# A change to a kernel

A Trainium2 kernel in raw Bass. Each change is traced through the code before it is run; then its result is given, and at the end why.

## The inputs

From the reference program:

~~~python
D_MODEL = 1024
BATCH = 1
SEQ = 256
DEPTH = 2
CHUNK = 64
N_MIXERS = 2
N_CONV_LAYERS = (DEPTH + 1) // 2
N_MLA_LAYERS = DEPTH // 2
D_FF = 2816
FFN_RES_WEIGHT = 0.5
CONV_WIDTH = 31
N_HEADS = 8
QK_NOPE = 128
QK_ROPE = 64
V_HEAD = 128
Q_LORA = 512
KV_LORA = 256
ROPE_THETA = 10000.0
Q_BLOCK = 128
RMS_EPS = 1e-6
POS_OFFSET_MAX = 65536
DEPTH_2 = 1
GRID_W = 64
CTX_LEN = 256
HG_HEADS = 4
HG_DK = 128
HG_DV = 128
HG_KEY = HG_HEADS * HG_DK
HG_VAL = HG_HEADS * HG_DV
HG_CHUNK = 64
ATT_HEADS = 8
ATT_KV_HEADS = 2
ATT_HEAD_DIM = 64
ATT_GROUPS = ATT_HEADS // ATT_KV_HEADS
ATT_Q = ATT_HEADS * ATT_HEAD_DIM
ATT_KV = ATT_KV_HEADS * ATT_HEAD_DIM
ROPE_AXIS_DIM = ATT_HEAD_DIM // 2
N_EXPERTS = 16
EC_CAPACITY_FACTOR = 2
EXPERT_FF = 1024
IN_SPLITS = (HG_KEY, HG_KEY, HG_KEY, HG_VAL, HG_VAL, ATT_Q, ATT_KV, ATT_KV, D_MODEL, D_MODEL)
IN_COLS = 3 * HG_KEY + 2 * HG_VAL + ATT_Q + 2 * ATT_KV + 2 * D_MODEL
N_MOD = 6
NORM_EPS = 1e-6
_drawn_inputs = setup_inputs
def setup_inputs(seed=0):
    out = dict(first_inputs(seed))
    for name, value in second_inputs(seed + 1).items():
        if name != "x":
            out[name + "_2"] = value
    return out
def setup_inputs(seed=0):
    import zlib
    import numpy as np
    out = dict(_drawn_inputs(seed))
    spreads = {}
    factors = {'ffn_norm1': 4.048,
     'mix_norm': 3.57,
     'ffn_norm2': 4.658,
     'conv_norm': 3.602,
     'mla_q_norm': 8.0,
     'mla_kv_norm': 8.0,
     'ctx_2': 4.542,
     'b_mod_2': 3.941,
     'norm2_g_2': 3.02,
     'hg_norm_g_2': 4.694,
     'q_norm_g_2': 8.0,
     'k_norm_g_2': 8.0}
    for name, (base, spread) in spreads.items():
        noise = np.random.default_rng([zlib.crc32(name.encode()), seed]).standard_normal(out[name].shape)
        drawn = base * np.exp(spread * noise) if base else spread * noise
        out[name] = __import__('jax').numpy.asarray(drawn.astype(out[name].dtype))
    for name, factor in factors.items():
        out[name] = (out[name] * factor).astype(out[name].dtype)
    return out
~~~

## The kernel

This version passes the check below. Parts that the changes do not touch are left out, as marked.

~~~python
from contextlib import ExitStack
import numpy as np
# ... lines 3 to 8 stand in the diff
ALU = mybir.AluOpType
ACT = mybir.ActivationFunctionType
AX_X = mybir.AxisListType.X
P = 128
D = 1024
KD = D // P
T = 256
TT = T // P
FF = 2816
EPS = 1e-6
SLOTS = 6
SLOT = 2048
FF_CHUNK = 256
FF_STEPS = FF // FF_CHUNK
CONV_W = 31
# ... lines 24 to 28 left out
N_MOD = 6
HG_HEADS = 4
ATT_HEADS, ATT_HD, ATT_KV = 8, 64, 2
ATT_SCALE = ATT_HD ** -0.5
EXPERTS, CAP, EFF = 16, 32, 1024
# ... lines 34 to 46 stand in the diff
ROWS_B = {"c_2": 0, "c_ctx_2": 8, "b_mod_2": 16, "norm1_g_2": 64, "norm2_g_2": 72, "hg_lb_logits_2": 80,
          "hg_norm_g_2": 96, "final_norm_g_2": 100}
N_ROWS_B = 108
CONST = {}
def constant_table():
# ... lines 52 to 81 left out
    at = 0
# ... lines 83 to 98 left out
def build(nc, x, positions, ffn_norm1, ffn1_w1, ffn1_w3, ffn1_w2, mix_norm, ffn_norm2, ffn2_w1, ffn2_w3, ffn2_w2,
# ... lines 100 to 111 left out
    with ExitStack() as ctx:
        def sb(name, shape, dt=F32):
            return ctx.enter_context(nc.sbuf_tensor(name, shape, dt))
        sems = {}
        def sem(name):
            if name not in sems:
                sems[name] = ctx.enter_context(nc.semaphore(name))
            return sems[name]
        ps = ctx.enter_context(nc.psum_tensor("banks", [P, 8, 512], F32))
        def banks(first, n):
            return ps[:, first:first + n, :].rearrange("p b c -> p (b c)")
        ring = sb("ring", [P, SLOTS, SLOT])
        h = sb("h", [P, KD, T])
        xn = sb("xn", [P, KD, 2 * T])
        squares = sb("squares", [P, KD, 2 * T])
# ... lines 127 to 131 left out
        vec_b = sb("vec_b", [P, N_ROWS_B])
        qk_gain = sb("qk_gain", [P, 2])
        w_dw = sb("w_dw", [P, KD, CONV_W])
        mod = sb("mod", [P, N_MOD * KD, 2])
        gain_mod = sb("gain_mod", [P, 3, KD])
        tok = sb("tok", [P, TT, D])
        silu_gate = sb("silu_gate", [P, 2, 512])
        hidden = sb("hidden", [P, 2, 2, T])
# ... lines 140 to 142 left out
        zero_w = sb("zero_w", [P, 512], BF16)
        eps_col = sb("eps_col", [P, 1])
        lb_tmp = sb("lb_tmp", [P, 3, 2, HG_HEADS])
        floor = sb("floor", [P, 2, 2, HG_HEADS])
# ... lines 147 to 153 stand in the diff
        ident, ones = const("ident"), const("ones")
        class Region:
            def __init__(self):
                self.at = 0
            def take(self, *shape, rows=P):
                n = int(np.prod(shape))
                view = arena[0:rows, self.at:self.at + n]
                self.at += n
                assert self.at <= ARENA, self.at
                names = [f"d{i}" for i in range(len(shape))]
                if len(shape) > 1:
                    sizes = dict(zip(names, shape))
                    view = view.rearrange(f"p ({' '.join(names)}) -> p {' '.join(names)}", **sizes)
# ... lines 167 to 177 stand in the diff
        rope_in, rope_a, rope_b = r2.take(5, T), r2.take(5, T), r2.take(5, T)
        v_tok, o_mla = r2.take(TT, MLA_HEADS, VH), r2.take(MLA_HEADS, T)
        mla_p, mla_pt = r2.take(2, 384), r2.take(2, 3, P)
        cos_t, sin_t, ang, turns, pos_f = (r2.take(T) for _ in range(5))
        r3 = Region()
        hg_q = r3.take(HG_HEADS, T)
# ... lines 184 to 215 left out
        half_g, half_u, half_y, gate_act = r4.take(512), r4.take(512), r4.take(512), r4.take(512)
        gate_sum, up_sum, hid_e, y_e = r4.take(512), r4.take(512), r4.take(512), r4.take(512)
        hid_t = r4.take(KD, CAP)
        aff, aff_e = r4.take(TT, EXPERTS), r4.take(TT, EXPERTS)
        aff_t, work_a, work_b, chosen, slot_t = (r4.take(T) for _ in range(5))
# ... lines 221 to 236 stand in the diff
                ("aq", 10), ("aq", 11), ("ak", 12), ("av", 12)] + [("ga", 13 + i) for i in range(4)] + \
               [("gb", 17 + i) for i in range(4)]
# ... lines 239 to 242 left out
        def _(sp):
            def load(n, src, view, more=0):
                wait_free(sp, n, more)
                sp.dma_start(view, src).then_inc(slot_full[n % SLOTS], 16)
            def cols(n, w, first, width, k_tiles):
                load(n, w.rearrange("(k p) c -> p k c", p=P)[:, :, first:first + width],
# ... lines 249 to 259 stand in the diff
                def up(n, w, c, more):
                    wait_free(sp, n, more)
                    src = w.rearrange("(k p) (s c) -> s p k c", p=P, c=FF_CHUNK)[bass.ds(c, 1)]
                    sp.dma_start(slot(n).rearrange("p (k c) -> p k c", k=KD),
                                 src.rearrange("o p k c -> p (o k) c")).then_inc(slot_full[n % SLOTS], 16)
                def down(n, c, more):
                    wait_free(sp, n, more)
                    src = w2.rearrange("(s k p) c -> s p k c", p=P, k=2)[bass.ds(c, 1)]
                    sp.dma_start(slot(n).rearrange("p (k c) -> p k c", k=2),
# ... lines 269 to 276 stand in the diff
                        down(n + 2, 2 * i + j, 6 * i)
                down(n0 + 32, FF_STEPS - 1, 0)
# ... lines 279 to 284 stand in the diff
            ffn(2)
            for j in range(4):
                cols(FIRST["mla_a"] + j, mla_w_a[0], 256 * j, 256 if j < 3 else ROPE, KD)
            for j in range(4):
                cols(FIRST["uq"] + j, mla_w_uq[0].rearrange("c h d -> c (h d)"), 384 * j, 384, 4)
# ... lines 290 to 302 left out
            with sp.Fori(0, EXPERTS) as e:
                for m, w in enumerate((w_exp_gate_2, w_exp_up_2, w_exp_down_2)):
                    for j in range(4):
                        n = FIRST["experts"] + 4 * m + j
                        wait_free(sp, n, 12 * e)
                        src = w[0].rearrange("e (j k p) c -> j e p k c", p=P, k=2)[j][bass.ds(e, 1)]
                        sp.dma_start(slot(n).rearrange("p (k c) -> p k c", k=2),
                                     src.rearrange("o p k c -> p (o k) c")).then_inc(slot_full[n % SLOTS], 16)
            for t in range(TT):
                sp.wait_ge(sem("rows_out"), 2 * t + 2)
                sp.dma_start(out[0].rearrange("(t p) d -> t p d", p=P)[t], tok[:, t, :]).then_inc(sem("stored"), 16)
            sp.wait_ge(sem("stored"), 16 * TT)
        @block.tensor
# ... lines 316 to 322 stand in the diff
                for t in range(TT):
                    last = pe.transpose(ps[:, 2 + k // 2, (k % 2) * T + t * P:(k % 2) * T + t * P + P],
                                        tok[:, t, k * P:k * P + P], ident)
            last.then_inc(sem("x_turned"), 1)
            pe.wait_ge(sem("rows_in"), 16 * (len(ROWS_A) + len(ROWS_B) + 1))
            pe.transpose(ps[:, 0, 0:N_ROWS_A], rows_a, ident[0:N_ROWS_A, 0:N_ROWS_A])
            pe.transpose(ps[:, 1, 0:N_ROWS_B], rows_b, ident[0:N_ROWS_B, 0:N_ROWS_B])
            for k in range(KD):
# ... lines 331 to 336 stand in the diff
                    last = mm(ps[:, 7, 2 * (4 * c + b):2 * (4 * c + b) + 2], mod_rows[:, c % 2, P * b:P * b + P],
                              const("cond_sel"), start=True, stop=True)
                last.then_inc(sem("mod_turned"), 1)
            pe.wait_ge(sem("cond_ready"), 1)
            for c in range(12):
                if c >= 2:
                    pe.wait_ge(sem("mod_copied"), c - 1)
                for half in range(2):
# ... lines 345 to 426 stand in the diff
            pe.wait_ge(sem("xn_ready"), 6)
            for j in range(4):
                n = FIRST["mla_a"] + j
# ... lines 430 to 441 left out
            pe.wait_ge(sem("xn_ready"), 8)
# ... lines 443 to 518 left out
            pe.wait_ge(sem("h_updated"), 6)
# ... lines 520 to 638 left out
            def att_values(u):
# ... lines 640 to 642 left out
                pair = hd // 2
# ... lines 644 to 718 left out
            with pe.Fori(0, EXPERTS) as e:
# ... lines 720 to 741 left out
                for d in range(KD):
                    half = d // 4
# ... lines 744 to 748 left out
            pe.wait_ge(sem("xn_ready"), 14)
# ... lines 750 to 755 left out
        def _(act):
            fn = act.activation
            for rows, table, inputs in ((rows_a, ROWS_A, vectors_a), (rows_b, ROWS_B, vectors_b)):
                for name, first in table.items():
                    src = as_rows(inputs[name])
                    act.dma_start(rows[first:first + src.shape[0], :], src).then_inc(sem("rows_in"), 16)
# ... lines 762 to 770 left out
            fn(h[:, :, :].rearrange("p k t -> p (k t)"), banks(2, 4), ACT.Copy).then_inc(sem("h_loaded"), 1)
            act.dma_start(tok[:, :, :], ctx_2[0].rearrange("(t p) d -> p t d", p=P)).then_inc(sem("ctx_in"), 16)
            act.wait_ge(sem("vectors_ready"), 1)
            fn(cond_pad[:, :, 0:2], vec_b[:, 0:2 * KD].rearrange("p (c k) -> p k c", c=2), ACT.Silu
# ... lines 775 to 785 stand in the diff
            def root(m, bank, dim, region=0, n=T):
                act.wait_ge(sem("sumsq_ready"), m)
                fn(std[:, region:region + n], ps[:, bank, 0:n], ACT.Ln, bias=eps_col[:, 0:1],
                   scale=1.0 / dim).then_inc(sem("log_ready"), 1)
                act.wait_ge(sem("log_ready"), m)
# ... lines 791 to 828 stand in the diff
            root(6, 4, D)
            act.wait_ge(sem("angles_ready"), 1)
            fn(sin_t, ang, ACT.Sin).then_inc(sem("trig_ready"), 1)
            fn(cos_t, turns, ACT.Sin).then_inc(sem("trig_ready"), 1)
            wait_done(act, FIRST["mla_a"] + 1)
            square(banks(0, 2).rearrange("p (k t) -> p k t", t=T), 0, T)
            wait_done(act, FIRST["mla_a"] + 2)
            square(banks(2, 1).rearrange("p (k t) -> p k t", t=T), 4, T)
            wait_done(act, FIRST["mla_a"] + 3)
# ... lines 838 to 840 left out
            for j in range(4):
                b = 5 if j % 2 == 0 else 0
                wait_done(act, FIRST["uq"] + j)
                fn(q_nope[:, 2 * j:2 * j + 2, :].rearrange("p a t -> p (a t)"), ps[:, b, :], ACT.Copy)
                fn(rope_in[:, j, :], ps[:, b + 1, 0:T], ACT.Copy).then_inc(sem("uq_taken"), 1)
# ... lines 846 to 858 left out
            def mla_copy(hd):
# ... lines 860 to 862 left out
                fn(mla_pt[:, hd % 2, :, :].rearrange("p b q -> p (b q)"), ps[:, 2 + hd % 2, 0:3 * P], ACT.Copy
                   ).then_inc(sem("mla_pt"), 1)
            for i in range(MLA_HEADS + 1):
                if i < MLA_HEADS:
# ... lines 867 to 873 stand in the diff
            root(10, 4, D)
            act.wait_ge(sem("ctx_turned"), 1)
            square(banks(0, 4).rearrange("p (k t) -> p k t", t=T), 0, T)
            root(11, 5, D, region=T)
            act.wait_ge(sem("xn_ready"), 10)
            square(h[:, :, :], 0, T)
            root(12, 6, D)
            for m, c, half in ((11, 1, 0), (12, 0, 1)):
                act.wait_ge(sem("xn_ready"), m)
# ... lines 883 to 934 left out
            fn(key_dec_t.rearrange("p d s c -> p (d s c)"), banks(0, 4), ACT.Copy).then_inc(sem("key_dec_t_ready"), 1)
            act.wait_ge(sem("state_product"), 1)
            fn(state0.rearrange("p d h v -> p (d h v)"), banks(4, 2), ACT.Copy).then_inc(sem("state_ready"), 1)
# ... lines 938 to 942 left out
            fn(o_sq.rearrange("p a t -> p (a t)"), banks(0, 2), ACT.Square).then_inc(sem("hg_sq_ready"), 1)
            act.wait_ge(sem("hg_sumsq"), 1)
            o_flat = o_hg.rearrange("p a t -> p (a t)")
            fn(o_flat, banks(2, 2), ACT.Ln, bias=eps_col[:, 0:1], scale=1.0 / P).then_inc(sem("hg_log"), 1)
# ... lines 947 to 949 left out
            fn(att_rinv, banks(4, 4), ACT.Ln, bias=eps_col[:, 0:1], scale=1.0 / ATT_HD).then_inc(sem("att_log"), 1)
# ... lines 951 to 971 left out
            fn(o_att.rearrange("p a t -> p (a t)"), banks(4, 2), ACT.Copy).then_inc(sem("o_att_ready"), 1)
            act.wait_ge(sem("h_updated"), 7)
            square(h[:, :, :], 0, T)
            root(13, 0, D)
            act.wait_ge(sem("xn_ready"), 13)
# ... lines 977 to 982 left out
            fn(tok[:, :, :].rearrange("p t d -> p (t d)"), banks(4, 4), ACT.Copy).then_inc(sem("rows_copied"), 1)
            for k in range(KD):
                act.wait_ge(sem("x_exp_product"), k + 1)
                fn(x_exp[:, k, :], ps[:, 4 + k % 4, :], ACT.Copy).then_inc(sem("x_exp_taken"), 1)
            act.wait_ge(sem("spread_taken"), EXPERTS // 2)
            act.wait_ge(sem("x_exp_taken"), KD)
            with act.Fori(0, EXPERTS) as e:
                n = FIRST["experts"]
                wait_done(act, n - 5, 12 * e)
                fn(x_cur[:, 0], x_exp[:, :, bass.ds(e * CAP, CAP)], ACT.Copy).then_inc(sem("x_cur_ready"), 1)
                wait_done(act, n + 3, 12 * e)
                fn(half_g[0:64, :], ps[64:128, 4, :], ACT.Copy).then_inc(sem("half_g_ready"), 1)
                act.wait_ge(sem("gate_sum_ready"), e + 1)
                fn(gate_act[0:64, :], gate_sum[0:64, :], ACT.Silu).then_inc(sem("gate_act_ready"), 1)
                wait_done(act, n + 7, 12 * e)
                fn(half_u[0:64, :], ps[64:128, 5, :], ACT.Copy).then_inc(sem("half_u_ready"), 1)
# ... lines 999 to 1002 left out
                fn(hid_t.rearrange("p (h c) s -> p h c s", h=2),
                   ps[:, 7, 0:256].rearrange("p (c h s) -> p h c s", c=4, h=2), ACT.Copy).then_inc(sem("hid_t_ready"), 1)
                wait_done(act, n + 11, 12 * e)
                fn(half_y[0:64, :], ps[64:128, 6, :], ACT.Copy).then_inc(sem("half_y_ready"), 1)
            act.wait_ge(sem("h_updated"), 8)
            square(h[:, :, :], 0, T)
            root(14, 4, D)
            for t in range(TT):
                for c in range(2):
                    act.wait_ge(sem("out_turned"), 2 * t + c + 1)
                    fn(tok[:, t, 512 * c:512 * c + 512], ps[:, 2 * t + c, :], ACT.Copy).then_inc(sem("rows_out"), 1)
        @block.vector
        def _(dve):
            steps = [0]
            def step(ins):
                ins.then_inc(sem("dve_step"), 1)
                steps[0] += 1
            def settle():
                dve.wait_ge(sem("dve_step"), steps[0])
            x_in = xn[:, :, T:2 * T]
            dve.memset(cond_pad, 0.0).then_inc(sem("pad_cleared"), 1)
# ... lines 1024 to 1028 left out
            dve.tensor_copy(w_dw[:, :, :].rearrange("p k w -> p (k w)"), ps[:, 6, 0:KD * CONV_W]
                            ).then_inc(sem("vectors_ready"), 1)
# ... lines 1031 to 1039 left out
            dve.tensor_tensor(b, lg[:, 1], m, ALU.subtract).then_inc(sem("floor_logits"), 1)
            dve.wait_ge(sem("floor_exp"), 1)
            step(dve.tensor_tensor(m, a, b, ALU.add))
            settle()
            step(dve.reciprocal(m, m))
            settle()
# ... lines 1046 to 1103 stand in the diff
                            step(dve.tensor_scalar(conv_acc[:, j, :], u, w_dw[:, j, 0:1], None, ALU.mult))
                            tap_done[j] = steps[0]
                        else:
                            dve.wait_ge(sem("dve_step"), tap_done[j])
                            ins = dve.scalar_tensor_tensor(conv_acc[:, j, :], u, w_dw[:, j, w:w + 1],
                                                           conv_acc[:, j, :], ALU.mult, ALU.add)
                            if w < CONV_W - 1:
                                step(ins)
# ... lines 1112 to 1121 stand in the diff
            step(dve.tensor_copy(pos_f, pos_i[:, :]))
            settle()
            step(dve.tensor_scalar(ang, pos_f, const("inv_freq"), None, ALU.mult))
            settle()
            step(dve.tensor_scalar(turns, ang, 1.0 / TWO_PI, ROUND_MAGIC, ALU.mult, ALU.add))
# ... lines 1127 to 1138 left out
            dve.wait_ge(sem("h_updated"), 4)
# ... lines 1140 to 1153 left out
            dve.tensor_tensor(rope_a, rope_a, rope_b, ALU.add).then_inc(sem("rope_ready"), 1)
# ... lines 1155 to 1174 left out
            for i in range(MLA_HEADS + 2):
# ... lines 1176 to 1178 left out
                    mla_norm(i)
                if i >= 2:
# ... lines 1181 to 1186 stand in the diff
            normed(11, xn[:, :, 0:T], banks(0, 4).rearrange("p (k t) -> p k t", t=T), gain_mod[:, 1, :], region=T)
            dve.wait_ge(sem("xn_ready"), 10)
            normed(12, x_in, h[:, :, :], gain_mod[:, 0, :])
# ... lines 1190 to 1267 left out
            dve.tensor_tensor(key_dec[:, 0], pre_c[:, 0, :, T:T + 1].to_broadcast([P, HG_HEADS, T]), pre_c[:, 0, :, 1:T + 1],
                              ALU.subtract).then_inc(sem("end_ready"), 1)
# ... lines 1270 to 1306 left out
            dve.tensor_tensor(att_kr[:, :, T:2 * T], rot[:, 4:6, :], sq[:, 4:6, :], ALU.add).then_inc(sem("att_ready"), 1)
# ... lines 1308 to 1329 left out
            dve.tensor_tensor(merged, merged, gate_b, ALU.add).then_inc(sem("merged_ready"), 1)
# ... lines 1331 to 1334 left out
            last.then_inc(sem("h_updated"), 1)
            dve.wait_ge(sem("h_updated"), 7)
# ... lines 1337 to 1353 left out
            src, other = aff_t, (work_a, work_b)
            for i in range(CAP // 8):
# ... lines 1356 to 1360 left out
                src = dst
# ... lines 1362 to 1384 left out
            with dve.Fori(0, EXPERTS) as e:
# ... lines 1386 to 1389 left out
                dve.tensor_tensor(up_sum[0:64, :], ps[0:64, 5, :], half_u[0:64, :], ALU.add).then_inc(sem("up_sum_ready"), 1)
# ... lines 1391 to 1394 left out
                dve.tensor_tensor(y_e[0:64, :], ps[0:64, 6, :], half_y[0:64, :], ALU.add).then_inc(sem("y_ready"), 1)
# ... lines 1396 to 1399 left out
            last.then_inc(sem("h_updated"), 1)
            dve.wait_ge(sem("h_updated"), 8)
# ... lines 1402 to 1421 left out
~~~

## The check

Each version is built for the chip and then run in the instruction-level simulator with its race detector on. The run must end, and the outputs must be finite and agree with the reference within bounds. A version can fail by a data race, a semaphore race, a deadlock, NaN or inf, wrong values, a read of memory that it has not written, or a refusal by the build. The simulator fills memory that was never written with NaN and refuses most reads of bytes that still belong to an earlier tile. The race detector takes semaphore waits and drains, with what follows from them, as order. Queue order serves between TensorE's matmuls and transposes, except in the row-tile case below; on another engine it does not order a compute instruction's write after an earlier compute instruction's read, whatever the distance. It also counts as data races, when nothing orders them, two engines on one PSUM bank and 32-partition quadrant, reads included; two matmuls from different row tiles of one tiling mode into one bank and quadrant; and two Pool instructions in which different Q7 cores both read or both write the same 16 partitions, the cores being counted from each operand's start partition. A wait on an engine's compute instruction covers its earlier compute instructions. Most reads of SBUF or PSUM bytes last written under another tensor's name are refused, padding included.

## Change 1, to the kernel above

~~~diff
--- before.py
+++ after.py
@@ -3,6 +3,7 @@
 import concourse.bass as bass
 from concourse import mybir
 F32 = mybir.dt.float32
+F32R = mybir.dt.float32r
 I32 = mybir.dt.int32
 U8 = mybir.dt.uint8
 BF16 = mybir.dt.bfloat16
@@ -34,13 +35,22 @@
 LEVELS = [64, 32, 16, 8, 4, 2, 1]
 ROUND_WIDE, ROUND_DIAG = len(LEVELS), len(LEVELS) + 1
 ROUNDS = len(LEVELS) + 2
-STREAM = [("mod", 24), ("ffn0", 33), ("pw1", 8), ("pw2", 4), ("ffn1", 33), ("ffn2", 33), ("mla_a", 4), ("uq", 4),
+STREAM = [("ffn0", 33), ("pw1", 8), ("mod", 24), ("pw2", 4), ("ffn1", 33), ("ffn2", 33), ("mla_a", 4), ("uq", 4),
           ("ukv", 2), ("mla_o", 4), ("ffn3", 33), ("w_in", 21), ("branch", 4), ("w_out", 4), ("experts", 12 * EXPERTS)]
 FIRST = {}
 _at = 0
 for _name, _n in STREAM:
     FIRST[_name] = _at
     _at += _n
+SPLIT = ("ffn0", "pw1", "pw2", "ffn1", "ffn2", "ffn3")
+HALF_BUFS = 4
+HALF = {}
+for _name, _n in STREAM:
+    if _name in SPLIT:
+        for _s in range(_n):
+            HALF[FIRST[_name] + _s] = 2 * len(HALF)
+X_SPLITS = {name: i for i, name in enumerate(SPLIT)}
+XN_HALF = {m: i + 1 for i, m in enumerate((1, 2, 3, 4, 5, 9))}
 ROWS_A = {"ffn_norm1": 0, "mix_norm": 16, "ffn_norm2": 32, "conv_norm": 48, "mla_q_norm": 56, "mla_kv_norm": 60,
           "final_norm": 62}
 N_ROWS_A = 70
@@ -147,7 +157,14 @@
         mla_stat = sb("mla_stat", [P, 4, MLA_HEADS, TT])
         att_stat = sb("att_stat", [P, 4, ATT_HEADS * TT])
         ARENA = 22100
+        arena_at = -(-nc.sbuf_base // 32) * 32
         arena = sb("arena", [P, ARENA])
+        LOW = (ARENA - HALF_BUFS * SLOT - 2 * KD * T - 8 * T) // 8 * 8
+        def split_tensor(name, shape, first):
+            return nc.alloc_sbuf_tensor_at(name, shape, F32R, offset=arena_at + 4 * first)
+        w_split = split_tensor("w_split", [P, HALF_BUFS, 2, SLOT // 2], LOW)
+        x_split = split_tensor("x_split", [P, 2, KD, T], LOW + HALF_BUFS * SLOT)
+        hid_split = split_tensor("hid_split", [P, 2, 2, 2, T], LOW + HALF_BUFS * SLOT + 2 * KD * T)
         def const(name, rows=P):
             a, b = CONST[name]
             return consts[0:rows, a:b]
@@ -167,11 +184,12 @@
                 return view
         r0 = Region()
         rows_a, rows_b, rows_dw = r0.take(P, rows=N_ROWS_A), r0.take(P, rows=N_ROWS_B), r0.take(D, rows=CONV_W)
-        cond_pad, mod_rows = r0.take(KD, 32), r0.take(2, 512)
         mask_in = r0.take(len(LEVELS) + 1, P).bitcast(I32)
         r1 = Region()
         PAD = CONV_W - 1
         conv_in, conv_acc, glu_sig = r1.take(KD, PAD + T), r1.take(KD, T), r1.take(2, 2 * T)
+        cond_pad, mod_rows = r1.take(KD, 32), r1.take(2, 512)
+        assert max(r0.at, r1.at) <= LOW
         r2 = Region()
         latent, latent_n = r2.take(6, T), r2.take(6, T)
         q_nope, k_nope = r2.take(MLA_HEADS, T), r2.take(MLA_HEADS, T)
@@ -221,16 +239,26 @@
         slot_tok = r4.take(TT, EXPERTS)
         top8 = r4.take(8)
         slot_full = [sem(f"slot_full_{i}") for i in range(SLOTS)]
-        slot_done = sem("slot_done")
+        slot_free = sem("slot_free")
+        half_done = sem("half_done")
         def wait_free(sp, n, more=0):
             if n >= SLOTS:
-                sp.wait_ge(slot_done, n - SLOTS + 1 + more)
+                sp.wait_ge(slot_free, n - SLOTS + 1 + more)
         def wait_full(pe, n, more=0):
             pe.wait_ge(slot_full[n % SLOTS], 16 * (n // SLOTS + 1) + more)
         def wait_done(eng, n, more=0):
-            eng.wait_ge(slot_done, n + 1 + more)
+            if n in HALF:
+                eng.wait_ge(half_done, HALF[n] + 2 + more)
+            else:
+                eng.wait_ge(slot_free, n + 1 + more)
         def slot(n):
             return ring[:, n % SLOTS, :]
+        def half_slot(n, o, columns):
+            if columns:
+                return slot(n).rearrange("p (k c) -> p k c", k=KD)[:, :, o * P:o * P + P]
+            return slot(n)[:, o * D:o * D + D].rearrange("p (k c) -> p k c", k=KD)
+        def half_part(n, o, part):
+            return w_split[:, (HALF[n] + o) % HALF_BUFS, part, :].rearrange("p (k c) -> p k c", k=KD)
         w_ffn = [(ffn1_w1[0], ffn1_w3[0], ffn1_w2[0]), (ffn2_w1[0], ffn2_w3[0], ffn2_w2[0]),
                  (ffn1_w1[1], ffn1_w3[1], ffn1_w2[1]), (ffn2_w1[1], ffn2_w3[1], ffn2_w2[1])]
         PROJ = [("q", 0), ("q", 1), ("ff", 2), ("ff", 3), ("fb", 4), ("fb", 5), ("i", 6), ("i", 7), ("g", 8), ("g", 9),
@@ -249,11 +277,6 @@
                      slot(n)[:, 0:k_tiles * width].rearrange("p (k c) -> p k c", k=k_tiles))
             sp.dma_start(consts[:, :], constants).then_inc(sem("consts_in"), 16)
             sp.dma_start(tok[:, :, :], x[0].rearrange("(t p) d -> p t d", p=P)).then_inc(sem("x_in"), 16)
-            for c in range(12):
-                for half in range(2):
-                    n = FIRST["mod"] + 2 * c + half
-                    load(n, w_mod_2[0].rearrange("(k p) c -> p k c", p=P)[:, 4 * half:4 * half + 4, 512 * c:512 * c + 512],
-                         slot(n).rearrange("p (k c) -> p k c", k=4))
             def ffn(f):
                 n0 = FIRST[f"ffn{f}"]
                 w1, w3, w2 = w_ffn[f]
@@ -269,8 +292,14 @@
                                  src.rearrange("o p k c -> p (o k) c")).then_inc(slot_full[n % SLOTS], 16)
                 up(n0, w1, 0, 0)
                 up(n0 + 1, w3, 0, 0)
-                with sp.Fori(0, FF_STEPS // 2) as i:
-                    for j in range(2):
+                first = 2 if f == 0 else 0
+                for c in range(first):
+                    n = n0 + 2 + 3 * c
+                    up(n, w1, c + 1, 0)
+                    up(n + 1, w3, c + 1, 0)
+                    down(n + 2, c, 0)
+                with sp.Fori(0, (FF_STEPS - 1 - first) // 2) as i:
+                    for j in range(first, first + 2):
                         n = n0 + 2 + 3 * j
                         up(n, w1, 2 * i + (1 + j), 6 * i)
                         up(n + 1, w3, 2 * i + (1 + j), 6 * i)
@@ -279,6 +308,11 @@
             ffn(0)
             for j in range(KD):
                 cols(FIRST["pw1"] + j, conv_w_pw1[0], D * (j % 2) + 256 * (j // 2), 256, KD)
+            for c in range(12):
+                for half in range(2):
+                    n = FIRST["mod"] + 2 * c + half
+                    load(n, w_mod_2[0].rearrange("(k p) c -> p k c", p=P)[:, 4 * half:4 * half + 4, 512 * c:512 * c + 512],
+                         slot(n).rearrange("p (k c) -> p k c", k=4))
             for j in range(4):
                 cols(FIRST["pw2"] + j, conv_w_pw2[0], 256 * j, 256, KD)
             ffn(1)
@@ -316,7 +350,19 @@
         def _(pe):
             mm = pe.matmul
             def done(ins):
-                ins.then_inc(slot_done, 1)
+                ins.then_inc(slot_free, 1)
+            def wait_split(n, o, more_slots=0):
+                if o == 0:
+                    pe.wait_ge(sem("half_split"), HALF[n] // 2 + 1 + more_slots)
+                else:
+                    pe.wait_ge(slot_free, n + 1 + more_slots)
+            def mm3(out_, n, o, k, moving, start, stop, **kw):
+                hi, lo = half_part(n, o, 0)[:, k, :], half_part(n, o, 1)[:, k, :]
+                mm(out_, hi, moving(0), start=start, stop=False, **kw)
+                mm(out_, hi, moving(1), start=False, stop=False, **kw)
+                return mm(out_, lo, moving(0), start=False, stop=stop, **kw)
+            def wait_x(name):
+                pe.wait_ge(sem("x_split_ready"), 2 * X_SPLITS[name] + 2)
             pe.wait_ge(sem("consts_in"), 16)
             pe.wait_ge(sem("x_in"), 16)
             for k in range(KD):
@@ -331,6 +377,74 @@
                 last = pe.transpose(ps[:, 6, k * CONV_W:(k + 1) * CONV_W], rows_dw[:, k * P:k * P + P],
                                     ident[0:CONV_W, 0:CONV_W])
             last.then_inc(sem("rows_turned"), 1)
+            def sum_squares(m, k_tiles, n, bank, first=0):
+                pe.wait_ge(sem("squares_ready"), m)
+                for k in range(k_tiles):
+                    last = mm(ps[:, bank, 0:n], ones[:, 0:P], squares[:, first + k, 0:n],
+                              start=(k == 0), stop=(k == k_tiles - 1))
+                last.then_inc(sem("sumsq_ready"), 1)
+            x_in = xn[:, :, T:2 * T]
+            def ffn(f, norm):
+                n0 = FIRST[f"ffn{f}"]
+                steps = FF_STEPS * f
+                sum_squares(norm, KD, T, 4)
+                for b in range(4):
+                    mm(banks(b, 1), zero_w[:, 0:P], zero_w[:, :], start=True, stop=False, skip_group_check=True)
+                def up(n, bank, more):
+                    for o in range(2):
+                        wait_split(n, o, more)
+                        for k in range(KD):
+                            last = mm3(ps[:, bank, o * T:o * T + T], n, o, k, lambda part: x_split[:, part, k, :],
+                                       start=(k == 0), stop=(k == KD - 1))
+                        last.then_inc(half_done, 1)
+                def down(n, c, more_slot, more):
+                    pe.wait_ge(sem("hid_split_ready"), steps + c + 1 + more)
+                    for o in range(2):
+                        wait_split(n, o, more_slot)
+                        for d in range(KD):
+                            last = mm3(ps[:, d // 2, (d % 2) * T:(d % 2) * T + T], n, o, d,
+                                       lambda part: hid_split[:, c % 2, part, o, :],
+                                       start=False, stop=False, skip_group_check=True)
+                        last.then_inc(half_done, 1)
+                wait_x(f"ffn{f}")
+                up(n0, 4, 0)
+                up(n0 + 1, 6, 0)
+                with pe.Fori(0, FF_STEPS // 2) as i:
+                    for j in range(2):
+                        n = n0 + 2 + 3 * j
+                        b = 4 + (1 + j) % 2
+                        up(n, b, 6 * i)
+                        up(n + 1, b + 2, 6 * i)
+                        down(n + 2, j, 6 * i, 2 * i)
+                down(n0 + 32, FF_STEPS - 1, 0, 0)
+            def split_product(n, bank):
+                for o in range(2):
+                    wait_split(n, o)
+                    for k in range(KD):
+                        last = mm3(ps[:, bank, o * T:o * T + T], n, o, k, lambda part: x_split[:, part, k, :],
+                                   start=(k == 0), stop=(k == KD - 1))
+                    last.then_inc(half_done, 1)
+            def square_product(name, n_slots, src, bank0=0, k_tiles=KD, half_cols=256):
+                for j in range(n_slots):
+                    n = FIRST[name] + j
+                    wait_full(pe, n)
+                    per = half_cols // P
+                    for o in range(per):
+                        tile = j * per + o
+                        for k in range(k_tiles):
+                            last = mm(ps[:, bank0 + tile // 2, (tile % 2) * T:(tile % 2) * T + T],
+                                      slot(n)[:, k * half_cols + o * P:k * half_cols + o * P + P], src[:, k, :],
+                                      start=(k == 0), stop=(k == k_tiles - 1))
+                    done(last)
+            pe.wait_ge(sem("vectors_ready"), 1)
+            ffn(0, 1)
+            sum_squares(2, KD, T, 4)
+            wait_x("pw1")
+            for j in range(KD):
+                n = FIRST["pw1"] + j
+                if j >= 4 and j % 2 == 0:
+                    pe.wait_ge(sem("glu_ready"), j // 2 - 1)
+                split_product(n, j % 4)
             def turn_mod(c):
                 pe.wait_ge(sem("mod_copied"), c + 1)
                 for b in range(4):
@@ -345,82 +459,17 @@
                     n = FIRST["mod"] + 2 * c + half
                     wait_full(pe, n)
                     for j in range(4):
-                        last = mm(ps[32 * j:32 * j + 32, c % 2, :], cond_pad[:, 4 * half + j, :],
+                        last = mm(ps[32 * j:32 * j + 32, 5 + c % 2, :], cond_pad[:, 4 * half + j, :],
                                   slot(n)[:, 512 * j:512 * j + 512], start=(half == 0), stop=(half == 1))
                     done(last)
                 if c >= 1:
                     turn_mod(c - 1)
             turn_mod(11)
-            def sum_squares(m, k_tiles, n, bank, first=0):
-                pe.wait_ge(sem("squares_ready"), m)
-                for k in range(k_tiles):
-                    last = mm(ps[:, bank, 0:n], ones[:, 0:P], squares[:, first + k, 0:n],
-                              start=(k == 0), stop=(k == k_tiles - 1))
-                last.then_inc(sem("sumsq_ready"), 1)
-            x_in = xn[:, :, T:2 * T]
-            def ffn(f, norm):
-                n0 = FIRST[f"ffn{f}"]
-                steps = FF_STEPS * f
-                sum_squares(norm, KD, T, 4)
-                pe.wait_ge(sem("xn_ready"), norm)
-                for b in range(4):
-                    mm(banks(b, 1), zero_w[:, 0:P], zero_w[:, :], start=True, stop=False, skip_group_check=True)
-                def up(n, bank, more):
-                    wait_full(pe, n, more)
-                    for half in range(2):
-                        for k in range(KD):
-                            last = mm(ps[:, bank, half * T:half * T + T],
-                                      slot(n)[:, k * FF_CHUNK + half * P:k * FF_CHUNK + half * P + P], x_in[:, k, :],
-                                      start=(k == 0), stop=(k == KD - 1))
-                    done(last)
-                def down(n, c, more_slot, more):
-                    wait_full(pe, n, more_slot)
-                    pe.wait_ge(sem("hidden_ready"), steps + c + 1 + more)
-                    for k in range(2):
-                        for d in range(KD):
-                            last = mm(ps[:, d // 2, (d % 2) * T:(d % 2) * T + T],
-                                      slot(n)[:, k * D + d * P:k * D + d * P + P], hidden[:, c % 2, k, :],
-                                      start=False, stop=False, skip_group_check=True)
-                    done(last)
-                up(n0, 4, 0)
-                up(n0 + 1, 6, 0)
-                with pe.Fori(0, FF_STEPS // 2) as i:
-                    for j in range(2):
-                        n = n0 + 2 + 3 * j
-                        b = 4 + (1 + j) % 2
-                        up(n, b, 16 * i)
-                        up(n + 1, b + 2, 16 * i)
-                        down(n + 2, j, 16 * i, 2 * i)
-                down(n0 + 32, FF_STEPS - 1, 0, 0)
-            def square_product(name, n_slots, src, bank0=0, k_tiles=KD, half_cols=256):
-                for j in range(n_slots):
-                    n = FIRST[name] + j
-                    wait_full(pe, n)
-                    per = half_cols // P
-                    for o in range(per):
-                        tile = j * per + o
-                        for k in range(k_tiles):
-                            last = mm(ps[:, bank0 + tile // 2, (tile % 2) * T:(tile % 2) * T + T],
-                                      slot(n)[:, k * half_cols + o * P:k * half_cols + o * P + P], src[:, k, :],
-                                      start=(k == 0), stop=(k == k_tiles - 1))
-                    done(last)
-            pe.wait_ge(sem("start_done"), 3)
-            ffn(0, 1)
-            sum_squares(2, KD, T, 4)
-            pe.wait_ge(sem("xn_ready"), 2)
-            for j in range(KD):
-                n = FIRST["pw1"] + j
-                wait_full(pe, n)
-                if j >= 4 and j % 2 == 0:
-                    pe.wait_ge(sem("glu_ready"), j // 2 - 1)
-                for o in range(2):
-                    for k in range(KD):
-                        last = mm(ps[:, j % 4, o * T:o * T + T], slot(n)[:, k * 256 + o * P:k * 256 + o * P + P],
-                                  x_in[:, k, :], start=(k == 0), stop=(k == KD - 1))
-                done(last)
             sum_squares(3, KD, T, 4)
-            pe.wait_ge(sem("conv_silu"), 1)
-            square_product("pw2", 4, x_in)
+            wait_x("pw2")
+            for j in range(4):
+                split_product(FIRST["pw2"] + j, j)
+            pe.wait_ge(sem("mod_ready"), 3)
             ffn(1, 4)
             ffn(2, 5)
             sum_squares(6, KD, T, 4)
@@ -775,11 +824,6 @@
                ).then_inc(sem("cond_ready"), 1)
             act.wait_ge(sem("floor_logits"), 1)
             fn(lb_tmp[:, 0:2], lb_tmp[:, 0:2], ACT.Exp).then_inc(sem("floor_exp"), 1)
-            for c in range(12):
-                wait_done(act, FIRST["mod"] + 2 * c + 1)
-                if c >= 2:
-                    act.wait_ge(sem("mod_turned"), c - 1)
-                fn(mod_rows[:, c % 2, :], ps[:, c % 2, :], ACT.Copy).then_inc(sem("mod_copied"), 1)
             def square(src, first, n):
                 k_tiles = src.shape[1]
                 fn(squares[:, first:first + k_tiles, 0:n], src, ACT.Square).then_inc(sem("squares_ready"), 1)
@@ -791,38 +835,92 @@
                 fn(rstd[:, region:region + n], std[:, region:region + n], ACT.Exp, scale=-0.5
                    ).then_inc(sem("rstd_ready"), 1)
             x_in = xn[:, :, T:2 * T]
+            def split_hi(n, o, columns=True, more_halves=0, more_full=0):
+                q = HALF[n] + o
+                if q >= HALF_BUFS:
+                    act.wait_ge(half_done, q - HALF_BUFS + 1 + more_halves)
+                if o == 0:
+                    if n >= 1 and n - 1 not in HALF:
+                        act.wait_ge(slot_free, n)
+                    wait_full(act, n, more_full)
+                fn(half_part(n, o, 0), half_slot(n, o, columns), ACT.Copy).then_inc(sem("half_hi"), 1)
+            def split_hi_slot(n, columns=True):
+                for o in range(2):
+                    split_hi(n, o, columns)
+            def x_hi(norm):
+                for g in range(2):
+                    if g == 0:
+                        act.wait_ge(sem("xn_half"), XN_HALF[norm])
+                    else:
+                        act.wait_ge(sem("xn_ready"), norm)
+                    fn(x_split[:, 0, 4 * g:4 * g + 4, :], x_in[:, 4 * g:4 * g + 4, :], ACT.Copy).then_inc(sem("x_hi"), 1)
             def ffn(f, norm):
                 n0 = FIRST[f"ffn{f}"]
                 steps = FF_STEPS * f
+                split_hi_slot(n0)
+                if f > 0:
+                    act.wait_ge(sem("h_updated"), {1: 2, 2: 3, 3: 5}[f])
                 square(h[:, :, :], 0, T)
+                split_hi_slot(n0 + 1)
                 root(norm, 4, D)
+                x_hi(norm)
                 def gate(n, c, more_slot, more):
                     wait_done(act, n, more_slot)
                     if c > 0:
                         act.wait_ge(sem("hidden_ready"), steps + c + more)
                     fn(silu_gate[:, c % 2, :], ps[:, 4 + c % 2, :], ACT.Silu).then_inc(sem("silu_ready"), 1)
+                def hidden_hi(c, more):
+                    act.wait_ge(sem("hidden_ready"), steps + c + 1 + more)
+                    fn(hid_split[:, c % 2, 0, :, :], hidden[:, c % 2, :, :], ACT.Copy).then_inc(sem("hid_hi"), 1)
                 gate(n0, 0, 0, 0)
                 with act.Fori(0, FF_STEPS // 2) as i:
                     for j in range(2):
-                        gate(n0 + 2 + 3 * j, 1 + j, 6 * i, 2 * i)
+                        n = n0 + 2 + 3 * j
+                        for s in range(3):
+                            for o in range(2):
+                                split_hi(n + s, o, s < 2, 12 * i, 16 * i)
+                            if s == 0:
+                                hidden_hi(j, 2 * i)
+                        gate(n, 1 + j, 12 * i, 2 * i)
+                split_hi_slot(n0 + 32, columns=False)
+                hidden_hi(FF_STEPS - 1, 0)
             act.wait_ge(sem("h_loaded"), 1)
             ffn(0, 1)
+            split_hi_slot(FIRST["pw1"])
             act.wait_ge(sem("h_updated"), 1)
             square(h[:, :, :], 0, T)
+            split_hi_slot(FIRST["pw1"] + 1)
             root(2, 4, D)
+            x_hi(2)
             for i in range(KD // 2):
+                if i < KD // 2 - 1:
+                    split_hi_slot(FIRST["pw1"] + 2 * i + 2)
+                    split_hi_slot(FIRST["pw1"] + 2 * i + 3)
                 wait_done(act, FIRST["pw1"] + 2 * i + 1)
                 if i >= 2:
                     act.wait_ge(sem("glu_ready"), i - 1)
                 fn(glu_sig[:, i % 2, :], ps[:, (2 * i + 1) % 4, :], ACT.Sigmoid).then_inc(sem("glu_sig_ready"), 1)
+            for c in range(12):
+                wait_done(act, FIRST["mod"] + 2 * c + 1)
+                if c >= 2:
+                    act.wait_ge(sem("mod_turned"), c - 1)
+                fn(mod_rows[:, c % 2, :], ps[:, 5 + c % 2, :], ACT.Copy).then_inc(sem("mod_copied"), 1)
+            split_hi_slot(FIRST["pw2"])
+            split_hi_slot(FIRST["pw2"] + 1)
             act.wait_ge(sem("conv_done"), KD)
             square(conv_acc, 0, T)
             root(3, 4, D)
-            act.wait_ge(sem("xn_ready"), 3)
-            fn(x_in, x_in, ACT.Silu).then_inc(sem("conv_silu"), 1)
-            act.wait_ge(sem("h_updated"), 2)
+            for g in range(2):
+                if g == 0:
+                    act.wait_ge(sem("xn_half"), XN_HALF[3])
+                else:
+                    act.wait_ge(sem("xn_ready"), 3)
+                x_g = x_in[:, 4 * g:4 * g + 4, :]
+                fn(x_split[:, 0, 4 * g:4 * g + 4, :], x_g, ACT.Silu)
+                fn(x_g, x_g, ACT.Silu).then_inc(sem("x_hi"), 1)
+            split_hi_slot(FIRST["pw2"] + 2)
+            split_hi_slot(FIRST["pw2"] + 3)
             ffn(1, 4)
-            act.wait_ge(sem("h_updated"), 3)
             ffn(2, 5)
             act.wait_ge(sem("h_updated"), 4)
             square(h[:, :, :], 0, T)
@@ -867,7 +965,6 @@
                     mla_exp(i)
                 if i >= 1:
                     mla_copy(i - 1)
-            act.wait_ge(sem("h_updated"), 5)
             ffn(3, 9)
             act.wait_ge(sem("h_updated"), 6)
             square(h[:, :, :], 0, T)
@@ -1046,58 +1143,88 @@
             step(dve.tensor_tensor(floor[:, 0], a, m, ALU.mult))
             settle()
             step(dve.tensor_scalar(floor[:, 1], floor[:, 0], -1.0, 1.0, ALU.mult, ALU.add))
-            dve.wait_ge(sem("mod_turned"), 12)
-            bias = vec_b[:, ROWS_B["b_mod_2"]:ROWS_B["b_mod_2"] + 48].unsqueeze(2).to_broadcast([P, 48, 2])
-            step(dve.tensor_tensor(mod[:, :, :], ps[:, 7, 0:96].rearrange("p (f c) -> p f c", c=2), bias, ALU.add))
-            settle()
-            for i, (first, c, g) in enumerate(((KD, 0, "norm1_g_2"), (KD, 1, "norm1_g_2"), (4 * KD, 0, "norm2_g_2"))):
-                ins = dve.scalar_tensor_tensor(gain_mod[:, i, :], mod[:, first:first + KD, c], 1.0,
-                                               vec_b[:, ROWS_B[g]:ROWS_B[g] + KD], ALU.add, ALU.mult)
-                ins.then_inc(sem("start_done"), 1)
-            dve.wait_ge(sem("start_done"), 3)
             def normed(m, dst, src, gain, region=0):
                 dve.wait_ge(sem("rstd_ready"), m)
                 k_tiles = dst.shape[1]
                 for k in range(k_tiles):
                     last = dve.scalar_tensor_tensor(dst[:, k, :], src[:, k, :], gain[:, k:k + 1],
                                                     rstd[:, region:region + T], ALU.mult, ALU.mult)
+                    if m in XN_HALF and k == 3:
+                        last.then_inc(sem("xn_half"), 1)
                 last.then_inc(sem("xn_ready"), 1)
+            def x_lo(name):
+                for g in range(2):
+                    dve.wait_ge(sem("x_hi"), 2 * X_SPLITS[name] + g + 1)
+                    hi, lo = (x_split[:, part, 4 * g:4 * g + 4, :] for part in range(2))
+                    dve.tensor_tensor(lo, x_in[:, 4 * g:4 * g + 4, :], hi.bitcast(F32), ALU.subtract
+                                      ).then_inc(sem("x_split_ready"), 1)
+            def split_lo(n, o, columns=True, more_halves=0):
+                dve.wait_ge(sem("half_hi"), HALF[n] + o + 1 + more_halves)
+                ins = dve.tensor_tensor(half_part(n, o, 1), half_slot(n, o, columns), half_part(n, o, 0).bitcast(F32),
+                                        ALU.subtract)
+                ins.then_inc(sem("half_split") if o == 0 else slot_free, 1)
+            def split_lo_slot(n, columns=True):
+                for o in range(2):
+                    split_lo(n, o, columns)
             def gains(name, layer=0):
                 return vec_a[:, ROWS_A[name] + KD * layer:ROWS_A[name] + KD * layer + KD]
-            def ffn(f, norm, gain):
+            def ffn(f, norm, gain, after=None):
                 n0 = FIRST[f"ffn{f}"]
                 done = FF_STEPS * f
+                split_lo_slot(n0 + 1)
                 normed(norm, x_in, h[:, :, :], gain)
+                x_lo(f"ffn{f}")
                 def combine(n, c, more_slot, more):
                     dve.wait_ge(sem("silu_ready"), done + c + 1 + more)
                     wait_done(dve, n, more_slot)
                     dve.tensor_tensor(hidden[:, c % 2, :, :].rearrange("p k t -> p (k t)"), silu_gate[:, c % 2, :],
                                       ps[:, 6 + c % 2, :], ALU.mult).then_inc(sem("hidden_ready"), 1)
-                combine(n0 + 1, 0, 0, 0)
+                    dve.wait_ge(sem("hid_hi"), done + c + 1 + more)
+                    dve.tensor_tensor(hid_split[:, c % 2, 1, :, :], hidden[:, c % 2, :, :],
+                                      hid_split[:, c % 2, 0, :, :].bitcast(F32), ALU.subtract
+                                      ).then_inc(sem("hid_split_ready"), 1)
                 with dve.Fori(0, FF_STEPS // 2) as i:
                     for j in range(2):
-                        combine(n0 + 3 + 3 * j, 1 + j, 6 * i, 2 * i)
+                        n = n0 + 2 + 3 * j
+                        for s in range(3):
+                            for o in range(2):
+                                split_lo(n + s, o, s < 2, 12 * i)
+                            if s == 0:
+                                combine(n - 1 - (j > 0), j, 12 * i, 2 * i)
+                split_lo_slot(n0 + 32, columns=False)
+                combine(n0 + 30, FF_STEPS - 1, 0, 0)
+                if after is not None:
+                    split_lo_slot(after)
                 wait_done(dve, n0 + 32)
                 hf = h[:, :, :].rearrange("p k t -> p (k t)")
                 dve.scalar_tensor_tensor(hf, banks(0, 4), 0.5, hf, ALU.mult, ALU.add).then_inc(sem("h_updated"), 1)
-            def add_product(last_slot):
+            def add_product(last_slot, after=None):
+                if after is not None:
+                    split_lo_slot(after)
                 wait_done(dve, last_slot)
                 hf = h[:, :, :].rearrange("p k t -> p (k t)")
                 dve.tensor_tensor(hf, banks(0, 4), hf, ALU.add).then_inc(sem("h_updated"), 1)
-            ffn(0, 1, gains("ffn_norm1", 0))
+            split_lo_slot(FIRST["ffn0"])
+            ffn(0, 1, gains("ffn_norm1", 0), after=FIRST["pw1"])
             dve.wait_ge(sem("h_updated"), 1)
             step(dve.memset(conv_in[:, :, 0:PAD], 0.0))
+            split_lo_slot(FIRST["pw1"] + 1)
             normed(2, x_in, h[:, :, :], gains("mix_norm", 0))
+            x_lo("pw1")
+            split_lo_slot(FIRST["pw1"] + 2)
+            split_lo_slot(FIRST["pw1"] + 3)
             tap_done = {}
-            for pair in range(KD // 2):
+            def glu(pair):
                 dve.wait_ge(sem("glu_sig_ready"), pair + 1)
                 dve.tensor_tensor(conv_in[:, 2 * pair:2 * pair + 2, PAD:PAD + T],
                                   ps[:, (2 * pair) % 4, :].rearrange("p (a t) -> p a t", t=T),
                                   glu_sig[:, pair % 2, :].rearrange("p (a t) -> p a t", t=T), ALU.mult
                                   ).then_inc(sem("glu_ready"), 1)
-                dve.wait_ge(sem("glu_ready"), pair + 1)
-                settle()
-                for w in range(CONV_W):
+            def taps(pair, first, last):
+                if first == 0:
+                    dve.wait_ge(sem("glu_ready"), pair + 1)
+                    settle()
+                for w in range(first, last):
                     for j in (2 * pair, 2 * pair + 1):
                         u = conv_in[:, j, w:w + T]
                         if w == 0:
@@ -1112,10 +1239,40 @@
                                 tap_done[j] = steps[0]
                             else:
                                 ins.then_inc(sem("conv_done"), 1)
+            glu(0)
+            taps(0, 0, 4)
+            split_lo_slot(FIRST["pw1"] + 4)
+            taps(0, 4, 8)
+            split_lo_slot(FIRST["pw1"] + 5)
+            glu(1)
+            taps(0, 8, 12)
+            split_lo_slot(FIRST["pw1"] + 6)
+            taps(0, 12, 16)
+            split_lo_slot(FIRST["pw1"] + 7)
+            taps(0, 16, CONV_W)
+            glu(2)
+            taps(1, 0, CONV_W)
+            glu(3)
+            taps(2, 0, CONV_W)
+            taps(3, 0, CONV_W)
+            split_lo_slot(FIRST["pw2"])
+            split_lo_slot(FIRST["pw2"] + 1)
             normed(3, x_in, conv_acc, gains("conv_norm"))
-            add_product(FIRST["pw2"] + 3)
+            x_lo("pw2")
+            split_lo_slot(FIRST["pw2"] + 2)
+            split_lo_slot(FIRST["pw2"] + 3)
+            dve.wait_ge(sem("mod_turned"), 12)
+            bias = vec_b[:, ROWS_B["b_mod_2"]:ROWS_B["b_mod_2"] + 48].unsqueeze(2).to_broadcast([P, 48, 2])
+            step(dve.tensor_tensor(mod[:, :, :], ps[:, 7, 0:96].rearrange("p (f c) -> p f c", c=2), bias, ALU.add))
+            settle()
+            for i, (first, c, g) in enumerate(((KD, 0, "norm1_g_2"), (KD, 1, "norm1_g_2"), (4 * KD, 0, "norm2_g_2"))):
+                ins = dve.scalar_tensor_tensor(gain_mod[:, i, :], mod[:, first:first + KD, c], 1.0,
+                                               vec_b[:, ROWS_B[g]:ROWS_B[g] + KD], ALU.add, ALU.mult)
+                ins.then_inc(sem("mod_ready"), 1)
+            dve.wait_ge(sem("mod_ready"), 3)
+            add_product(FIRST["pw2"] + 3, after=FIRST["ffn1"])
             dve.wait_ge(sem("h_updated"), 2)
-            ffn(1, 4, gains("ffn_norm2", 0))
+            ffn(1, 4, gains("ffn_norm2", 0), after=FIRST["ffn2"])
             dve.wait_ge(sem("h_updated"), 3)
             ffn(2, 5, gains("ffn_norm1", 1))
             dve.wait_ge(sem("positions_in"), 16)
@@ -1181,6 +1338,7 @@
                     mla_take(i - 2)
             add_product(FIRST["mla_o"] + 3)
             dve.wait_ge(sem("h_updated"), 5)
+            split_lo_slot(FIRST["ffn3"])
             ffn(3, 9, gains("ffn_norm2", 1))
             dve.wait_ge(sem("h_updated"), 6)
             normed(10, h[:, :, :], h[:, :, :], gains("final_norm"))
~~~

### Trace

**Step 1. The hunks in order.**
- `F32R` is a new dtype.
- `STREAM` moves "mod" behind "pw1". `HALF`, `X_SPLITS` and `XN_HALF` are new index tables.
- `w_split`, `x_split` and `hid_split` are placed inside the arena above `LOW`. `cond_pad` and `mod_rows` move from r0 to r1.
- `slot_done` becomes `slot_free` plus `half_done`.
- SP: the mod loads move, and ffn0 peels two chunks.
- PE: three F32R products per weight half. mod moves to banks 5 and 6, after pw1.
- ACT: `split_hi`, `x_hi`, `hidden_hi`; pw2's Silu is done twice; the mod copies move.
- DVE: `split_lo`, `x_lo`, the low part of hidden, conv taps in pieces, the mod gains moved behind the convolution.

**Step 2. Space.** LOW = (22100 − 8192 − 4096 − 2048)//8·8 = 7760. r1 takes 2288 + 2048 + 1024 + 256 + 1024 = 6640 and r0 takes 2304, so the assert holds. The last split tensor ends at 7760 + 14336 = 22096, inside 22100. `cond_pad` now begins at element 5360, past r0's end, so the row tables and `conv_in` leave it alone.

**Step 3. Indices.** `HALF[...] = 2 * len(HALF)` evaluates its right side before inserting, so ffn0 has 0, 2, ..., 64, pw1 begins at 66, pw2 at 82 and ffn1 at 90. A loop trip covers 6 slots and 12 halves; 6 % SLOTS and 12 % HALF_BUFS are both 0. Static buffer indices therefore stay right in `Fori`.

SP for ffn0 issues slots 0 and 1, peels 2 to 7, then runs (11 − 1 − 2)//2 = 4 trips from n = 8, and ends with slot 32. That is 33 loads, with chunk 10 last.

**Step 4. Can two engines' increments of `slot_free` mix?** DVE counts split slots and PE counts the others. PE starts mod (slot 41) after `wait_split(40, 1)`, which is slot_free ≥ 41. ACT starts pw2 (65) after `act.wait_ge(slot_free, n)`, and DVE follows through `half_hi`. ffn3's first split takes the same wait, because the mla_o slot before it is not in HALF. PE enters mla_a and w_in after waiting on the last ffn half. The count is one ordered chain.

**Step 5. Weight halves.** ACT writes half q after half_done ≥ q − 3, so PE has finished with half q − 4. DVE reads the high part after `half_hi`. PE waits on `half_split` for o = 0 and on `slot_free` for o = 1. SP refills a slot only after DVE's o = 1 subtraction, which itself follows ACT's read. Every reuse is closed.

**Step 6. The ffn loop, by trips.** At i=0, j=0, DVE splits n0+2 and then runs `combine(n0+1, 0)`. At j=1 it runs `combine(n0+3, 1)`, which is chunk 1's w3 slot.

At i=1, j=0 the wait reaches slot n0+7, whereas chunk 2's w3 slot is n0+6. Does the extra wait hang? Slot n0+7 is down(1). It needs hid_split_ready for chunk 1 and its own split, and DVE did both in the previous trip. It is only late.

The last `combine(n0+30, 10)` names chunk 10's slot exactly. ACT's `split_hi(n0+7)` needs n0+5 done, and PE reaches that after down(0), whose hidden split is finished.

**Step 7. Hidden buffers and banks.** ACT writes `hid_split[c % 2]` after half_done covers slot n0+3c, past down(c−2) at n0+3c−2. DVE rewrites `hidden` after waits that pass through PE's down(c−2), which covers DVE's own old read too. PE refills banks 4 and 6 after `hid_split_ready`, which follows ACT's and DVE's reads. Zeroing banks 0 to 3 for ffn1 follows squares_ready 4, hence h_updated 2.

**Step 8. pw1 and mod.** ACT's pw1 splits run two slots ahead. DVE splits 4 and 5 among taps of pair 0, then `glu(1)`, then 6 and 7. PE's j=4 waits on glu_ready 1 and j=6 on glu_ready 2; each is reachable, so no cycle appears. mod writes bank 5 or 6 again after `mod_copied` ≥ c − 1. Bank 7 is read by DVE before `mod_ready`, which PE awaits before ffn1.

**Step 9. x_in and x_split.** `xn_half` fires at k == 3 and covers tiles 0 to 3, so `x_hi` reads finished tiles while DVE writes others. `x_lo` waits per group. In ffn0, pw1 and later, the next `normed` follows PE's use of the split, which orders the old DVE and ACT reads.

**Step 10. pw2's double Silu.** The lines are:
`fn(x_split[:, 0, 4 * g:4 * g + 4, :], x_g, ACT.Silu)`
`fn(x_g, x_g, ACT.Silu).then_inc(sem("x_hi"), 1)`

For g=0 the first instruction reads xn tiles 0 to 3, columns T to 2T. The second writes those same bytes. Is there a wait between them? None: the first carries no increment at all, and nothing stands between the two.

The Trainium skill (PSUM) calls ScalarE's queue strict FIFO. That is issue order, and the check states that outside TensorE queue order does not order a write after an earlier read. The second instruction's own read of `x_g` is inside the one operation; the first instruction's read is a separate access. The replaced code had only the single in-place Silu, so the pair is new. The g=1 pair repeats the pattern on tiles 4 to 7. In values the pair would probably be right, but the order is missing on every schedule.

**Step 11. Remaining places.** The ffn3 splits overwrite r2 space after slot_free covers mla_o, whose operands were the last MLA readers. DVE writes `pos_f` after `wait_done(n0 + 32)` of ffn2, so PE has left the split tensors. F32R operands are paired on both matmul sides, and the DVE subtractions read the high part bitcast to F32 under its own tensor name. How the builder treats `alloc_sbuf_tensor_at` over the arena is not in the printed lines.

**Step 12. Weighing.** The slot, half and hidden protocols hold, and no deadlock was found. The one open access is ACT's unsignalled read of `x_g` followed directly by ACT's write of `x_g` before pw2. It is met on every schedule, in the convolution layer, before any output. A refusal by the build over the overlapping allocation would come earlier, but no line supports it. The forecast is a data race on `xn` between two ScalarE instructions.

Verdict before the run: it fails with a data race (chance of passing: 16 in 100).

### Result

The version passed the check.

## Why change 1 passed

A near version failed with a data race:

~~~text
RaceCondition: Single-core race (core 0)
WRITE(ring) without proper synchronization with prior op WRITE(ring) that updates slot_full_2 to 16, but this WRITE only waited on slot_full_2 >= 0. Both are SDMA packets (numbered per (queue, engine) ring, over the whole run, in the order their producers registered them): prior is packets on HWDGE queue of SP (qSPDynamicHW) engines 0,1,2,3,4,5,6,7,8,9,10,11,12,13,14,15 (#4 on engine 0); current is packets on HWDGE queue of SP (qSPDynamicHW) engines 0,1,2,3,4,5,6,7,8,9,10,11,12,13,14,15 (#10 on engine 0): same ring (engine 0), but no packet from #4 up to (not including) #10 carries DMB or WB,  [cut]
[cut]
~~~

From that version to this one:

~~~diff
--- before.py
+++ after.py
@@ -293,6 +293,12 @@
                 up(n0, w1, 0, 0)
                 up(n0 + 1, w3, 0, 0)
-                with sp.Fori(0, FF_STEPS // 2) as i:
-                    for j in range(2):
+                first = 2 if f == 0 else 0
+                for c in range(first):
+                    n = n0 + 2 + 3 * c
+                    up(n, w1, c + 1, 0)
+                    up(n + 1, w3, c + 1, 0)
+                    down(n + 2, c, 0)
+                with sp.Fori(0, (FF_STEPS - 1 - first) // 2) as i:
+                    for j in range(first, first + 2):
                         n = n0 + 2 + 3 * j
                         up(n, w1, 2 * i + (1 + j), 6 * i)
~~~

The fragile place was SP's ffn0 loop. `wait_free` tests `if n >= SLOTS` while the kernel is built, on the static `n`. With "mod" moved, ffn0 begins at slot 0, so the near version's `for j in range(2)` gives n = 2 to 7. For n = 2 to 5 no wait is emitted on any trip, and `6 * i` never counts.

On trip 1 static slot 2 stands for slot 8, the same ring place. The message agrees: after the constants, x and slots 0 and 1, slot 2 is `#4` and slot 8 is `#10`, and that write "only waited on slot_full_2 >= 0".

Here `first = 2 if f == 0 else 0` peels slots 2 to 7. The loop's `range(first, first + 2)` starts at n = 8, so every load waits: slot 8 for `slot_free` ≥ 3, after DVE's last split of slot 2. Four trips and chunk 10 complete the 33 loads. In the kernel before the change, 24 mod slots came first, so every loop `n` was at least 26.

The rule comes from the code and the message.

The trace in hindsight. Step 10 went wrong. It took `fn(x_split[:, 0, 4 * g:4 * g + 4, :], x_g, ACT.Silu)` followed by `fn(x_g, x_g, ACT.Silu)` as a certain race, from the stated rule about a write after an earlier read. The detector did not report the pair. No printed line orders it, and the run does not say why it was accepted; the second instruction's own read of the same bytes may stand in for the first (not run). That sits badly with the check's wording. The Trainium skill's strict FIFO for ScalarE gives issue order only, so the pass settles nothing about the pair on a chip.

Step 5 closed SP's refills without opening `wait_free`, whose `if n >= SLOTS` drops the wait for small `n`. Step 3 had the numbers, "peels 2 to 7, then runs ... from n = 8", but did not ask what the peel was for. Step 5's conclusion holds, for a reason it did not give. Step 12's "every schedule" falls with step 10.

To carry over. When a stream is reordered so that a hardware loop starts at a small slot number, check every wait guarded by a Python test on the static index: the loop body keeps or loses that wait for all trips; peeling the first ring's worth of loads, as here, is one cure.
